# A change to a kernel

A Trainium2 kernel in raw Bass. Each change is traced through the code before it is run; then its result is given, and at the end why.

## The inputs

From the reference program:

~~~python
D_MODEL = 1024
BATCH = 1
SEQ = 256
DEPTH = 1
HEAD_DIM = 64
ATTN_GROUPS = ((128, 1), (512, 4), (2048, 16))
N_GROUPS = len(ATTN_GROUPS)
ATTN_HEADS_PER_GROUP = 4
ATTN_GROUP_WIDTH = ATTN_HEADS_PER_GROUP * HEAD_DIM
Q_BLOCK = 128
ROPE_THETA = 10000.0
RWKV_HEADS = 8
RWKV_WIDTH = RWKV_HEADS * HEAD_DIM
DECAY_LORA = 32
ICLR_LORA = 32
GATE_LORA = 96
RWKV_GN_EPS = 64e-5
D_FF = 4 * D_MODEL
PLE_DIM = 256
NORM_EPS = 1e-6
ATTN_QKV_COLS = 3 * N_GROUPS * ATTN_GROUP_WIDTH
RWKV_SPLITS = (RWKV_WIDTH, 2 * RWKV_WIDTH, 3 * RWKV_WIDTH,
               3 * RWKV_WIDTH + DECAY_LORA, 3 * RWKV_WIDTH + DECAY_LORA + ICLR_LORA)
RWKV_COLS = 3 * RWKV_WIDTH + DECAY_LORA + ICLR_LORA + GATE_LORA
GATE_COLS = 2 * D_MODEL
IN_COLS = ATTN_QKV_COLS + RWKV_COLS + GATE_COLS
SB_HEADS = 4
DSA_HEADS = 4
NSA_HEADS = 4
BRANCH_WIDTH = 4 * HEAD_DIM
IDX_HEADS = 4
IDX_DIM = 64
DSA_TOPK = 256
CMP_LEN = 32
CMP_STRIDE = 16
CMP_HIDDEN = 128
SEL_LEN = 64
SEL_TOPN = 16
WINDOW = 512
def setup_inputs(seed=0):
    out = dict(first_inputs(seed))
    for name, value in second_inputs(seed + 1).items():
        if name != "x":
            out[name + "_2"] = value
    return out
def setup_inputs(seed=0):
    import zlib
    import numpy as np
    out = dict(_drawn_inputs(seed))
    spreads = {}
    factors = {'rwkv_k_k': 6.16,
     'rwkv_k_a': 3.393,
     'rwkv_ln_w': 3.925,
     'rwkv_ln_b': 4.059,
     'mix_post_norm': 3.843,
     'ffn_pre_norm': 4.05,
     'ffn_post_norm': 4.598,
     'ple_post_norm': 4.829,
     'norm_mix_2': 3.307,
     'cmp_pos_k_2': 8.0,
     'cmp_w1_k_2': 3.588,
     'cmp_w2_k_2': 3.198,
     'cmp_pos_v_2': 6.583,
     'norm_mem_q_2': 8.0,
     'norm_mem_kv_2': 8.0,
     'norm_ffn_2': 2.813}
    for name, (base, spread) in spreads.items():
        noise = np.random.default_rng([zlib.crc32(name.encode()), seed]).standard_normal(out[name].shape)
        drawn = base * np.exp(spread * noise) if base else spread * noise
        out[name] = __import__('jax').numpy.asarray(drawn.astype(out[name].dtype))
    for name, factor in factors.items():
        out[name] = (out[name] * factor).astype(out[name].dtype)
    return out
~~~

## The kernel

This version passes the check below. Parts that the changes do not touch are left out, as marked.

~~~python
from contextlib import ExitStack
import math
import numpy as np
import concourse.bass as bass
from concourse import mybir
F32 = mybir.dt.float32
ALU = mybir.AluOpType
ACT = mybir.ActivationFunctionType
AX = mybir.AxisListType.X
NEG = -1e30
TAKEN = -3e38
EPS = 1e-6
# ... lines 13 to 26 left out
VEC = [("mix_pre_norm", 8), ("rwkv_mu", 14), ("rwkv_w0", 4), ("rwkv_a0", 4), ("rwkv_k_k", 4), ("rwkv_k_a", 4),
       ("rwkv_r_k", 4), ("rwkv_ln_w", 4), ("rwkv_ln_b", 4), ("ffn_pre_norm", 8), ("norm_mix_2", 8),
       ("norm_mem_q_2", 8), ("norm_mem_kv_2", 8), ("norm_ffn_2", 8), ("pos", 32)]
VOFF = {}
for _name, _n in VEC:
    VOFF[_name] = sum(n for m, n in VEC[:len(VOFF)])
def shape_constants():
# ... lines 34 to 42 left out
    same = r // 64 == s // 64
# ... lines 44 to 60 left out
    for t in range(2):
        keep = n <= r + 128 * t
        c[:, C_CMA + 15 * t:C_CMA + 15 * (t + 1)] = np.where(keep, 0, NEG)
        c[:, C_CMM + 15 * t:C_CMM + 15 * (t + 1)] = keep
    inv = np.float32(10000.0) ** (-np.arange(0, 64, 2, dtype=np.float32) / np.float32(64))
    ang = (np.arange(256, dtype=np.float32)[None, :] * inv[:, None]).astype(np.float32)
    cos, sin = np.cos(ang), np.sin(ang)
    c[:, C_COS:C_COS + 256] = np.tile(cos, (4, 1))
    c[:, C_SIN:C_SIN + 256] = np.tile(sin, (4, 1))
    c[0:64, C_COSC:C_COSC + 256] = np.tile(cos, (2, 1))
# ... lines 71 to 76 stand in the diff
    def wait(self, toks):
        for t in toks:
            if t is None or len(t) == 0:
                continue
            if isinstance(t, list) or not isinstance(t[0], str):
                self.wait(t)
            elif self.seen.get(t[0], 0) < t[2]:
                self.seen[t[0]] = t[2]
                self.todo.append(lambda e, t=t: e.wait_ge(t[1], t[2]))
    def __call__(self, fn, toks, signal=True):
        self.wait(toks)
        if signal:
            self.n += 1
            self.todo.append(lambda e: fn(e).then_inc(self.sem[1], 1))
            return (self.sem[0], self.sem[1], self.n)
# ... lines 92 to 96 left out
class Banks:
    def __init__(self, banks):
        self.free = [(b, None) for b in banks]
    def get(self):
# ... lines 101 to 107 stand in the diff
        PSUM = ctx.enter_context(nc.psum_tensor("psum", [128, 8, 512], F32))
        NARENA = 52700
        arena = ctx.enter_context(nc.sbuf_tensor("arena", [128, NARENA], F32))
        PE, V, S, G = [Engine(sem(n)) for n in ("s_pe", "s_dve", "s_act", "s_pool")]
        SP = Engine(None)
        def view(off, n):
            return arena[:, off:off + n]
        def view3(off, a, b):
            return arena[:, off:off + a * b].rearrange("p (a b) -> p a b", a=a)
        def bc(ap, n):
            return ap.unsqueeze(2).broadcast_to([ap.shape[0], ap.shape[1], n])
        def rep(ap, n):
            return ap.unsqueeze(1).broadcast_to([ap.shape[0], n, ap.shape[1]])
        def tt(E, o, a, b, op, *toks):
            return E(lambda e: e.tensor_tensor(o, a, b, op), toks)
        def ts(E, o, a, s1, s2, op0, op1, *toks):
            if op1 is None:
                return E(lambda e: e.tensor_scalar(o, a, s1, None, op0), toks)
            return E(lambda e: e.tensor_scalar(o, a, s1, s2, op0, op1), toks)
        def stt(o, a, s, b, op0, op1, *toks):
            return V(lambda e: e.scalar_tensor_tensor(out=o, in0=a, scalar=s, in1=b, op0=op0, op1=op1), toks)
        def cp(E, o, a, *toks):
            if E is S:
                return S(lambda e: e.activation(o, a, ACT.Copy), toks)
            return E(lambda e: e.tensor_copy(o, a), toks)
        def act(o, a, f, *toks, bias=0.0, scale=1.0, accum=None):
            if accum is None:
                return S(lambda e: e.activation(o, a, f, bias=bias, scale=scale), toks)
            return S(lambda e: e.activation(o, a, f, bias=bias, scale=scale, accum_out=accum), toks)
# ... lines 137 to 140 left out
        def mset(E, o, v, *toks):
            return E(lambda e: e.memset(o, v), toks)
        def mm(o, l, r, start, stop, *toks, sig=False):
            return PE(lambda e: e.matmul(o, l, r, start=start, stop=stop), toks, signal=sig)
        def tr(o, a, *toks, sig=False):
            n = a.shape[0]
            b = a.base_partition()
            idn = arena[b:b + n, OC + C_ID + b:OC + C_ID + b + n]
            return PE(lambda e: e.transpose(o, a, idn), toks, signal=sig)
        dma_count = {}
        def dma(E, o, a, sm, *toks):
            E.wait(toks)
# ... lines 153 to 164 stand in the diff
            o = small_at[0]
            small_at[0] += n
            assert small_at[0] <= OU, "small"
            return arena[:, o:o + n]
        uT = view3(OU, 8, 256)
        ident = view(OC + C_ID, 128)
        def const(off, n):
            return arena[:, OC + off:OC + off + n]
        def vec(name, i, n=1, p=128):
            o = OV + VOFF[name] + i
            return arena[0:p, o:o + n]
        ring_sem = [sem(f"s_w{i}") for i in range(NR)]
        ring_free = [None] * NR
        ring_at = [0]
        def wload(pieces):
            n = ring_at[0] % NR
            ring_at[0] += 1
            slot = view(OR + 2048 * n, 2048)
            tok = None
            for put, src in pieces:
                tok = dma(SP, put(slot), src, ring_sem[n], ring_free[n])
            ring_free[n] = [(None,)]
            return n, slot, tok
        def wfree(n, *toks):
            ring_free[n] = list(toks)
        def wcols(W, c0, w, k0, nk, d0, width):
            src = W[128 * k0:128 * (k0 + nk), c0:c0 + w].rearrange("(k p) n -> p k n", p=128)
            return (lambda s: s[:, 0:nk * width].rearrange("p (k n) -> p k n", k=nk)[:, :, d0:d0 + w], src)
# ... lines 193 to 217 stand in the diff
                yield
        def gemm_t(slots, lhs, dep, banks, w, K):
            k = 0
            for pieces, nk in slots:
                wn, slot, wt = wload(pieces)
                w3 = slot[:, 0:nk * w].rearrange("p (k n) -> p k n", k=nk)
                for kk in range(nk):
                    for i in range(2):
                        b, bt = banks[i]
                        t = mm(b[:, 0:w], lhs[:, k, 128 * i:128 * i + 128], w3[:, kk, :], k == 0, k == K - 1,
                               dep, wt, bt, sig=(kk == nk - 1 and i == 1))
                    k += 1
                    if kk % 2 == 1:
                        yield
                wfree(wn, t)
            return t
# ... lines 234 to 285 stand in the diff
            b2, bt = PB.get()
            t_r = mm(b2[:, 0:256 * n], const(C_ROT, 128), zs, True, True, t_z, bt, sig=True)
            t_s = tt(V, dst, halves(b2)[:, 0:n, :], rep(sin, n), ALU.mult, t_r)
            PB.put(b2, t_s)
            t_d = tt(G, dst, dst, t1, ALU.add, t_s, t_c)
            return [t_z], t_d
        def drive(main, *turns):
            turns, k, more = list(turns), 0, True
            while more or turns:
# ... lines 295 to 299 left out
                if turns:
# ... lines 301 to 304 left out
                    except StopIteration:
                        k %= len(turns)
                        turns = [x for x in turns[k:] + turns[:k] if x is not g]
                        k = 0
        def alone(g):
            while True:
                try:
# ... lines 312 to 354 stand in the diff
            P + 15360 + 1024 * i for i in range(10)] + [P + 26624, P + 27648, P + 28672, P + 29696]
        ZS = [view3(oQ + 514 * i, 2, 257) for i in range(2)]
        D = [view3(oQ + 1028 + 512 * i, 2, 256) for i in range(2)]
        t_zs0 = [mset(G, z[:, :, 0:1], 0.0) for z in ZS]
        w_in = A["w_in"][0]
        zprev = [None, None]
        t_zm = {}
        def evac_rwkv(bank, n, tok):
            b = n % 2
            z, d = ZS[b], D[b]
            if n < 6:
                ps = [(128, 0, 2)]
            else:
                ps = [(64, 0, 1), (96, 1, 1)]
            frees, last = [], None
            for p, j, m in ps:
                t1 = cp(S, z[0:p, j:j + m, 1:257], halves(bank)[0:p, j:j + m, :], tok, zprev[b], t_zs0)
                frees.append(t1)
                t2 = tt(G, d[0:p, j:j + m, :], z[0:p, j:j + m, 0:256], z[0:p, j:j + m, 1:257], ALU.subtract, t1, zprev[b])
                for q in range(m):
                    c = 2 * n + j + q
                    last = stt(zm[0:p, c, :], d[0:p, j + q, :], vec("rwkv_mu", c, 1, p), z[0:p, j + q, 1:257],
                               ALU.mult, ALU.add, t2)
                    t_zm[c] = last
            zprev[b] = last
            return frees
        B0 = 2304
        plan = [([(B0 + 256 * n, 256, 0)], [128, 128]) for n in range(6)]
        plan = plan[2:4] + plan[0:2] + plan[4:6]
# ... lines 384 to 390 stand in the diff
        o_attn = view3(NARENA - 512, 2, 256)
        o_rwkv = view3(P + 13824, 4, 256)
        E4, CS, CSC, Q4, Qi, Qx, A4, KK, KM = [view(o, 1024) for o in (oE, oCS, oCSC, oQ, oQi, oQx, oA, oKK, oKM)]
        G4, BON = view(oG, 1024), view(oBON, 1024)
        TMP = view(oBK, 1024)
# ... lines 396 to 414 left out
        rw = {}
        def rwkv_side():
# ... lines 417 to 444 left out
            wfree(lo_n, (PE.sem[0], PE.sem[1], PE.n))
# ... lines 446 to 515 left out
            Y, YC = view(R + 1024, 512), view(R + 1536, 512)
# ... lines 517 to 743 left out
        side = rwkv_side()
# ... lines 745 to 757 left out
        mT = view3(P + 4096, 8, 256)
        tm = [view3(P + 8704 + 512 * i, 2, 256) for i in range(4)]
        t_m = {}
        mfree = [None] * 4
        def evac_up1(bank, n, tok):
            t = tt(V, mT[:, 2 * n:2 * n + 2, :], halves(bank), gates[:, 2 * n:2 * n + 2, :], ALU.mult, tok, t_gate)
            t_m[n] = t
            return [t]
        def evac_up2(bank, n, tok):
            t = tt(V, tm[n], halves(bank), gates[:, 8 + 2 * n:10 + 2 * n, :], ALU.mult, tok, t_gate)
            t_m[n] = tt(G, mT[:, 2 * n:2 * n + 2, :], mT[:, 2 * n:2 * n + 2, :], tm[n], ALU.add, t, t_m[n])
            return [t]
        wide = [([(256 * n, 256, 0)], [128, 128]) for n in range(4)]
        alone(gemm_f(A["w_attn_up"][0], wide, 2, evac_up1, o_attn, rw["attn"]))
# ... lines 772 to 803 stand in the diff
        def evac_relu2(bank, n, tok):
            t = act(rl[n % 2], halves(bank), ACT.Relu, tok, rlf[n % 2])
            t2 = tt(V, hid[:, 2 * n:2 * n + 2, :], halves(bank), rl[n % 2], ALU.mult, t)
# ... lines 807 to 901 stand in the diff
        t_rc, t_qa, rprev2 = {}, [], [None, None]
        t_vt2 = []
        def evac_a(bank, n, tok):
            if n < 2:
                t = cp(S, QA[:, 2 * n:2 * n + 2, :], halves(bank), tok)
# ... lines 907 to 918 left out
        plan2 = [([(0, 256, 0)], [128, 128]), ([(256, 256, 0)], [128, 128]), ([(768, 256, 0)], [128, 128]),
                 ([(1152, 256, 0)], [128, 128]), ([(1476, 256, 0)], [128, 128]),
# ... lines 921 to 926 stand in the diff
        wsc, g12 = small(8), small(24)
        for i in range(2):
            b = banks[i][0]
            fr = [cp(S, vt[:, i, 0:256], b[:, 0:256], t)]
            fr.append(act(g12[:, 12 * i:12 * i + 12], b[:, 448:460], ACT.Sigmoid, t))
            for d in range(2):
                fr.append(cp(V, vt[:, i, 256:640].rearrange("p (n d v) -> p n d v", n=3, d=2)[:, :, d, :],
                             b[:, 256:448].rearrange("p (n v) -> p n v", n=3), t, fr[1]))
# ... lines 935 to 941 stand in the diff
            SPL = view(P + 27688, 1536)
            TM = view(P + 29224, 1536)
# ... lines 944 to 947 left out
            for par in range(2):
                half = slice(64 * par, 64 * par + 64)
# ... lines 950 to 957 left out
                ta = stt(zz[:, :, 0:256], halves(b0), 0.125, rep(st[:, 0:256], 2), ALU.mult, ALU.add, t)
# ... lines 959 to 1012 left out
        def turn4(E, eT, W, te, pool, et_free, toks=None):
# ... lines 1014 to 1030 left out
        def dsa():
# ... lines 1032 to 1035 left out
            E = view3(W0 + 1856, 4, 256)
# ... lines 1037 to 1086 left out
        def nsa():
# ... lines 1088 to 1143 left out
            E = view3(P + 9216, 4, 256)
# ... lines 1145 to 1208 left out
        mT = view3(P + 17920, 8, 256)
        tm = [view3(P + 19968 + 512 * i, 2, 256) for i in range(4)]
        t_m = {}
        tmr = [None] * 4
        def evac_up(br):
            def f(bank, n, tok):
                g = gate2[:, 8 * br + 2 * n:8 * br + 2 * n + 2, :]
                m = mT[:, 2 * n:2 * n + 2, :]
                if br == 0:
                    t_m[n] = t = tt(V, m, halves(bank), g, ALU.mult, tok, t_g2)
                    return [t]
                t = tt(V, tm[n], halves(bank), g, ALU.mult, tok, tmr[n])
                t_m[n] = tmr[n] = tt(G, m, m, tm[n], ALU.add, t, t_m[n])
                return [t]
# ... lines 1223 to 1239 stand in the diff
        def evac_mq(bank, n, tok):
            t_mq.append(cp(S, mq, halves(bank), tok))
            return [t_mq[-1]]
        alone(gemm_f(A["w_mem_q_2"][0], [([(0, 256, 0)], [128, 128])], 8, evac_mq, uT, t_u))
        t_om = []
        def mem_side(i):
            o = P + 11776 + 2048 * i
            E, eT = view3(o, 4, 256), view(o + 1024, 1024)
# ... lines 1248 to 1250 left out
            banks = [pool.get() for _ in range(2)]
            te = []
# ... lines 1253 to 1265 left out
            _, tT = turn4(E, eT, 256, te, pool, None)
            yield
            e4 = eT.rearrange("p (j h t) -> p j h t", j=2, h=4)
            for par in range(2):
                half = slice(64 * par, 64 * par + 64)
                bank, bt = pool.get()
                for hh in range(2):
                    h = 2 * hh + par
                    for j in range(2):
                        t = mm(bank[half, 128 * hh:128 * hh + 128], memV[:, j, 64 * h:64 * h + 64], e4[:, j, h, :], j == 0, j == 1,
                               tT, t_mv, bt, sig=(j == 1))
                t = cp(S, oM[half, :, 128 * i:128 * i + 128], bank[half, 0:256].rearrange("p (h t) -> p h t", h=2), t)
                pool.put(bank, t)
# ... lines 1279 to 1287 stand in the diff
        t_hid = []
        def evac_swiglu(bank, n, tok):
            a, b = bank[:, 0:256], bank[:, 256:512]
            s_ = sl[n % 2]
            t = act(s_, a, ACT.Sigmoid, tok, slf[n % 2])
            t = tt(V, s_, s_, a, ALU.mult, t)
            t = tt(V, hid[:, n, :], s_, b, ALU.mult, t)
            slf[n % 2] = t
# ... lines 1296 to 1315 stand in the diff
            SP.run(e)
        @block.gpsimd
        def _(e):
            G.run(e)
        @block.scalar
        def _(e):
            S.run(e)
        @block.tensor
        def _(e):
            PE.run(e)
        @block.vector
        def _(e):
# ... lines 1328 to 1334 left out
def kernel(**inputs):
# ... lines 1336 to 1340 left out
    arrays, args = {}, {}
    for name in _INS:
        a = _np.ascontiguousarray(inputs[name])
        arrays[f"in_{name}_dram"] = a
        args[name] = nc.dram_tensor(f"in_{name}_dram", a.shape, _mybir.dt.from_np(a.dtype), kind="ExternalInput").ap()
    c = shape_constants()
# ... lines 1347 to 1352 stand in the diff
~~~

## The check

Each version is built for the chip and then run in the instruction-level simulator with its race detector on. The run must end, and the outputs must be finite and agree with the reference within bounds. A version can fail by a data race, a semaphore race, a deadlock, NaN or inf, wrong values, a read of memory that it has not written, or a refusal by the build. The simulator fills memory that was never written with NaN and refuses most reads of bytes that still belong to an earlier tile. The race detector takes semaphore waits and drains, with what follows from them, as order. Queue order serves between TensorE's matmuls and transposes, except in the row-tile case below; on another engine it does not order a compute instruction's write after an earlier compute instruction's read, whatever the distance. It also counts as data races, when nothing orders them, two engines on one PSUM bank and 32-partition quadrant, reads included; two matmuls from different row tiles of one tiling mode into one bank and quadrant; and two Pool instructions in which different Q7 cores both read or both write the same 16 partitions, the cores being counted from each operand's start partition. A wait on an engine's compute instruction covers its earlier compute instructions. Most reads of SBUF or PSUM bytes last written under another tensor's name are refused, padding included.

## Change 1, to the kernel above

~~~diff
--- before.py
+++ after.py
@@ -71,6 +71,22 @@
     c[64:128, C_COSC:C_COSC + 256] = 1
     c[0:64, C_SINC:C_SINC + 256] = np.tile(sin, (2, 1))
     return c
+def vectors(inputs):
+    v = np.zeros((128, 128), np.float32)
+    for name, n in VEC[:-1]:
+        a, o = np.asarray(inputs[name]).reshape(-1), VOFF[name]
+        if name == "rwkv_mu":
+            v[:, o:o + 12] = a[:1536].reshape(12, 128).T
+            v[0:64, o + 12] = a[1536:1600]
+            v[0:96, o + 13] = a[1600:1696]
+        else:
+            v[:, o:o + n] = a.reshape(n, 128).T
+    o = VOFF["pos"]
+    v[0:64, o:o + 32] = np.asarray(inputs["cmp_pos_k_2"])[0].T
+    v[64:128, o:o + 32] = np.asarray(inputs["cmp_pos_v_2"])[0].T
+    return v
+def p_by_features(inputs):
+    return np.ascontiguousarray(np.asarray(inputs["p"])[0, 0].T.reshape(2, 128, 256).transpose(1, 0, 2))
 class Engine:
     def __init__(self, sem):
         self.sem, self.n, self.todo, self.seen = sem, 0, [], {}
@@ -101,7 +117,7 @@
         return self.free.pop(0)
     def put(self, bank, *toks):
         self.free.append((bank, list(toks)))
-def program(nc, A, consts, out):
+def program(nc, A, consts, vecs, pt, out):
     with ExitStack() as ctx:
         def sem(name):
             return (name, ctx.enter_context(nc.semaphore(name)))
@@ -153,12 +169,13 @@
             dma_count[sm[0]] = dma_count.get(sm[0], 0) + 16
             E.todo.append(lambda e: e.dma_start(o, a).then_inc(sm[1], 16))
             return (sm[0], sm[1], dma_count[sm[0]])
-        NR = 7
+        NR = 6
         OR, OC = 0, NR * 2048
         OV = OC + C_END
         OS = OV + 128
         OU = OS + 512
-        P = OU + 2048
+        OPE = OU + 2048
+        P = OPE + 2048
         small_at = [OS]
         assert P + 30720 <= NARENA - 512, (P, NARENA)
         def small(n):
@@ -193,25 +210,53 @@
         PG = Banks([PSUM[:, i, :] for i in (0, 1)])
         PA = Banks([PSUM[:, i, :] for i in (2, 3, 4)])
         PB = Banks([PSUM[:, i, :] for i in (5, 6, 7)])
+        class P4:
+            @staticmethod
+            def get():
+                return (PG if PG.free else PA).get()
+            @staticmethod
+            def put(bank, *toks):
+                (PG if len(PG.free) < 2 else PA).put(bank, *toks)
         def halves(bank):
             return bank.rearrange("p (a b) -> p a b", a=2)
         def quarters(bank):
             return bank.rearrange("p (a b) -> p a b", a=4)
-        def gemm_f(W, plan, K, evac, rhs, dep, pool=None):
+        def gemm_f(W, plan, K, evac, rhs, dep, head=0, pool=None):
+            def load(n):
+                wn, slot, wt = wload([wcols(W, c0, w, 0, K, d0, 256) for c0, w, d0 in plan[n][0]])
+                return wn, slot[:, 0:K * 256].rearrange("p (k n) -> p k n", k=K), wt
             pool = pool or PG
-            for n, (pieces, widths) in enumerate(plan):
-                wn, slot, wt = wload([wcols(W, c0, w, 0, K, d0, 256) for c0, w, d0 in pieces])
-                w3 = slot[:, 0:K * 256].rearrange("p (k n) -> p k n", k=K)
+            if head:
+                got = []
+                for n in range(head):
+                    got.append((load(n), pool.get()))
+                last = [None] * head
+                for i in range(2):
+                    for n in range(head):
+                        (wn, w3, wt), (bank, bt) = got[n]
+                        off = 0
+                        for j, m in enumerate(plan[n][1]):
+                            for k in range(K):
+                                o = 256 * j + 128 * i
+                                last[n] = mm(bank[0:m, o:o + 128], w3[:, k, off:off + m], rhs[:, k, 128 * i:128 * i + 128],
+                                             k == 0, k == K - 1, dep[i], wt, bt, sig=(k == K - 1))
+                            off += 128 if m == 128 else m
+                            yield
+                        if i == 1:
+                            wfree(wn, last[n])
+                            pool.put(bank, *evac(bank, n, last[n]))
+            for n in range(head, len(plan)):
+                wn, w3, wt = load(n)
                 bank, bt = pool.get()
                 off = 0
-                for j, m in enumerate(widths):
+                for j, m in enumerate(plan[n][1]):
                     for k in range(K):
                         t = mm(bank[0:m, 256 * j:256 * j + 256], w3[:, k, off:off + m], rhs[:, k, :], k == 0, k == K - 1,
                                dep, wt, bt, sig=(k == K - 1))
                         if K == 8 and k == 3:
                             yield
                     off += 128 if m == 128 else m
-                    if j + 1 < len(widths):
+                    if j + 1 < len(plan[n][1]):
                         yield
                 wfree(wn, t)
                 pool.put(bank, *evac(bank, n, t))
@@ -234,52 +279,64 @@
         def rstd(ss, o, n, eps, *toks):
             t = ts(V, o, ss, 1.0 / n, eps, ALU.mult, ALU.add, *toks)
             return tt(G, o, o, mh.broadcast_to([128, o.shape[1]]), ALU.pow, t)
-        def norm_t(src, xn, gname, dst, toks, gain=True):
-            ss, rs = small(2), small(2)
+        def norm_x(i, src, xn, ss, rs, *toks):
+            t = act(xn[:, i, :], src[:, i, :], ACT.Square, *toks, accum=ss)
+            t = rstd(ss, rs, 1024, EPS, t)
+            return ts(V, xn[:, i, :], src[:, i, :], rs, None, ALU.mult, None, t)
+        def turn_x(i, x, gname, dst, t):
             last = []
-            for i in range(2):
-                if gain:
-                    t = act(xn[:, i, :], src[:, i, :], ACT.Square, toks[i], accum=ss[:, i:i + 1])
-                    t = rstd(ss[:, i:i + 1], rs[:, i:i + 1], 1024, EPS, t)
-                    t = ts(V, xn[:, i, :], src[:, i, :], rs[:, i:i + 1], None, ALU.mult, None, t)
-                    x = xn
+            for b in range(2):
+                bank, bt = PB.get()
+                for c in range(4):
+                    tp = tr(bank[:, 128 * c:128 * c + 128], x[:, i, 512 * b + 128 * c:512 * b + 128 * c + 128],
+                            t, bt, sig=(c == 3))
+                o = dst[:, 4 * b:4 * b + 4, 128 * i:128 * i + 128]
+                if gname is None:
+                    te = cp(S, o, quarters(bank), tp)
                 else:
-                    t, x = toks[i], src
-                for b in range(2):
-                    bank, bt = PB.get()
-                    for c in range(4):
-                        tp = tr(bank[:, 128 * c:128 * c + 128], x[:, i, 512 * b + 128 * c:512 * b + 128 * c + 128],
-                                t, bt, sig=(c == 3))
-                    o = dst[:, 4 * b:4 * b + 4, 128 * i:128 * i + 128]
-                    if gain:
-                        te = tt(V, o, quarters(bank), bc(vec(gname, 4 * b, 4), 128), ALU.mult, tp)
-                    else:
-                        te = cp(S, o, quarters(bank), tp)
-                    PB.put(bank, te)
-                    last.append(te)
-                    yield
+                    te = tt(V, o, quarters(bank), bc(vec(gname, 4 * b, 4), 128), ALU.mult, tp)
+                PB.put(bank, te)
+                last.append(te)
+                yield
             return last
-        def post_norm(y, gname, h, hsrc, toks, htoks, tmp):
-            wn, slot, wt = wload([(lambda s: s[:, 0:1024], A[gname].rearrange("a n -> (a n)").partition_broadcast(128))])
-            ss, rs = small(4), small(2)
-            done, read = [], []
-            for i in range(2):
-                for n in range(2):
-                    t = act(tmp[:, i, 512 * n:512 * n + 512], y[i][n], ACT.Square, toks[i][n],
-                            accum=ss[:, 2 * i + n:2 * i + n + 1])
-                t = tt(V, rs[:, i:i + 1], ss[:, 2 * i:2 * i + 1], ss[:, 2 * i + 1:2 * i + 2], ALU.add, t)
-                t = rstd(rs[:, i:i + 1], rs[:, i:i + 1], 1024, EPS, t)
-                r = []
-                for n in range(2):
-                    c = slice(512 * n, 512 * n + 512)
-                    t2 = stt(tmp[:, i, c], y[i][n], rs[:, i:i + 1], slot[:, c], ALU.mult, ALU.mult, t, wt)
-                    r.append(t2)
-                    t3 = tt(G, h[:, i, c], hsrc[:, i, c], tmp[:, i, c], ALU.add, t2, htoks)
-                done.append(t3)
-                read.append(r)
-                yield
-            wfree(wn, t2)
-            return done, read
+        def norm_t(i, src, xn, gname, dst, *toks):
+            t = norm_x(i, src, xn, small(1), small(1), *toks)
+            yield
+            return (yield from turn_x(i, xn, gname, dst, t))
+        def gain_load(gname):
+            a = A[gname].rearrange("a n -> (a n)") if gname != "norm_final_2" else A[gname]
+            return wload([(lambda s: s[:, 0:1024], a.partition_broadcast(128))])
+        def post_norm(i, y, gain, h, hsrc, tmp, t, *toks):
+            _, slot, wt = gain
+            ss, rs = small(2), small(1)
+            for n in range(2):
+                tq = act(tmp[:, i, 512 * n:512 * n + 512], y[n], ACT.Square, t, accum=ss[:, n:n + 1])
+            tq = tt(V, rs, ss[:, 0:1], ss[:, 1:2], ALU.add, tq)
+            tq = rstd(rs, rs, 1024, EPS, tq)
+            r = []
+            for n in range(2):
+                c = slice(512 * n, 512 * n + 512)
+                r.append(stt(tmp[:, i, c], y[n], rs, slot[:, c], ALU.mult, ALU.mult, tq, wt))
+            return tt(V, h[:, i, :], hsrc[:, i, :], tmp[:, i, :], ALU.add, r, toks), r
+        def beside(main, side, lag):
+            res = [None, None]
+            live = [True, True]
+            def step(q, g):
+                if live[q]:
+                    try:
+                        next(g)
+                    except StopIteration as e:
+                        live[q], res[q] = False, e.value
+            step(1, side)
+            n = 0
+            while live[0]:
+                step(0, main)
+                n += 1
+                if n > lag:
+                    step(1, side)
+            while live[1]:
+                step(1, side)
+            return res
         def rope(bank, n, tok, dst, cos, sin, zs, t1, prev):
             t_z = cp(S, zs, halves(bank)[:, 0:n, :], tok, prev)
             t_c = tt(G, t1, zs, rep(cos, n), ALU.mult, t_z, prev)
@@ -312,43 +369,46 @@
                     next(g)
                 except StopIteration as e:
                     return e.value
-        s_i, s_c, s_x, s_v = sem("s_i"), sem("s_c"), sem("s_x"), sem("s_v")
+        s_i, s_c, s_x, s_v, s_p = sem("s_i"), sem("s_c"), [sem("s_x0"), sem("s_x1")], sem("s_v"), sem("s_p")
         mh = small(1)
         t_mh = mset(G, mh, -0.5)
         x_sb = view3(P + 24576, 2, 1024)
         xn = view3(P + 26624, 2, 1024)
         x_d = A["x"][0].rearrange("(i p) d -> p i d", p=128)
-        t_x = [dma(SP, x_sb[:, i, :], x_d[:, i, :], s_x) for i in range(2)]
-        t_x = [t_x[1], t_x[1]]
+        pT = view3(P + 21504, 2, 256)
+        t_p = dma(SP, pT, pt, s_p)
+        ple_n, ple_w, t_pw = wload([wcols(A["w_ple"][0], 0, 1024, 0, 2, 0, 1024)])
+        t_x = [dma(S, x_sb[:, i, :], x_d[:, i, :], s_x[i]) for i in range(2)]
         t_id = dma(S, const(0, 128), consts[:, 0:128], s_i)
-        vrow = view(P, 128)
-        t0 = mset(G, vrow, 0.0)
-        for name, n in VEC[:-1]:
-            o = VOFF[name]
-            src = A[name]
-            if name == "rwkv_mu":
-                dma(S, vrow[o:o + 12, :], src[0, 0:1536].rearrange("(c p) -> c p", p=128), s_v, t0)
-                dma(S, vrow[o + 12:o + 13, 0:64], src[0:1, 1536:1600], s_v)
-                dma(S, vrow[o + 13:o + 14, 0:96], src[0:1, 1600:1696], s_v)
-                continue
-            flat = src.rearrange("a h d -> (a h d)") if name == "rwkv_r_k" else src.rearrange("a n -> (a n)")
-            dma(S, vrow[o:o + n, :], flat.rearrange("(c p) -> c p", p=128), s_v, t0)
-        o = VOFF["pos"]
-        dma(S, vrow[o:o + 32, 0:64], A["cmp_pos_k_2"][0], s_v)
-        t_vr = dma(S, vrow[o:o + 32, 64:128], A["cmp_pos_v_2"][0], s_v)
+        t_v = dma(S, view(OV, 128), vecs, s_v)
         t_c = dma(S, const(128, C_END - 128), consts[:, 128:C_END], s_c)
-        bank, bt = PB.get()
-        tp = tr(bank[:, 0:128], vrow, t_vr, t_id, sig=True)
-        t_v = cp(V, view(OV, 128), bank[:, 0:128], tp)
-        PB.put(bank, t_v)
-        PE.wait([t_c])
-        V.wait([t_c])
-        S.wait([t_v])
-        G.wait([t_c, t_v])
         omka = small(4)
         G.wait([t_mh])
+        V.wait([t_v])
         t_omka = ts(V, omka, vec("rwkv_k_a", 0, 4), -1.0, 1.0, ALU.mult, ALU.add, t_v)
-        t_u = alone(norm_t(x_sb, xn, "mix_pre_norm", uT, t_x))
+        pE = view3(OPE, 2, 1024)
+        t_pe = []
+        def ple_in():
+            w3 = ple_w.rearrange("p (k n) -> p k n", k=2)
+            for i in range(2):
+                for n in range(2):
+                    b, bt = PA.get()
+                    for k in range(2):
+                        t = mm(b, pT[:, k, 128 * i:128 * i + 128], w3[:, k, 512 * n:512 * n + 512], k == 0, k == 1, t_p, t_pw,
+                               bt, sig=(k == 1))
+                    t_pe.append(cp(S, pE[:, i, 512 * n:512 * n + 512], b, t))
+                    PA.put(b, t_pe[-1])
+                    yield
+            wfree(ple_n, t)
+        n0 = norm_t(0, x_sb, xn, "mix_pre_norm", uT, t_x[0])
+        n1 = norm_t(1, x_sb, xn, "mix_pre_norm", uT, t_x[1])
+        next(n0)
+        next(n1)
+        alone(ple_in())
+        PE.wait([t_id])
+        t_u = [alone(n0)]
+        PE.wait([t_c])
+        S.wait([t_v])
         R = P + 11776
         zm = view3(R, 14, 256)
         oE, oCS, oCSC, oQ, oQi, oQx, oA, oKK, oKM, oAR, oG, oBON, oVT, oBK = [
@@ -384,7 +444,17 @@
         order = [2, 3, 0, 1, 4, 5]
         plan = [([(B0 + 1536, 160, 0)], [64, 96])] + plan
         order = [6] + order
-        alone(gemm_f(w_in, plan, 8, lambda b, n, t: evac_rwkv(b, order[n], t), uT, t_u))
+        t_u.append([])
+        def norm1():
+            t_u[1] += yield from n1
+        zg = gemm_f(w_in, plan, 8, lambda b, n, t: evac_rwkv(b, order[n], t), uT, t_u, head=2)
+        nn = norm1()
+        for _ in range(2):
+            next(zg)
+        alone(nn)
+        alone(zg)
+        V.wait([t_c])
+        G.wait([t_c, t_v])
         lo_n, lo, t_lo = wload([
             (lambda s: s[0:32, 0:512], A["rwkv_w2"][0]), (lambda s: s[32:64, 0:512], A["rwkv_a2"][0]),
             (lambda s: s[0:96, 512:1024], A["rwkv_g2"][0])])
@@ -772,32 +842,58 @@
         alone(gemm_f(A["w_rwkv_up"][0], wide, 4, evac_up2, o_rwkv, rw["out"]))
         H = view3(P + 7168, 2, 1024)
         XN = view3(P + 9216, 2, 1024)
-        def full(W, lhs, dep, K, pools):
-            got = [[None] * 2 for _ in range(2)]
-            t = None
-            for n in range(2):
-                banks = [pools[n].get() for _ in range(2)]
-                slots = [([wcols(W, 512 * n, 512, k, min(4, K - k), 0, 512)], min(4, K - k)) for k in range(0, K, 4)]
-                t = yield from gemm_t(slots, lhs, dep, banks, 512, K)
-                for i in range(2):
-                    got[i][n] = (banks[i][0], t, pools[n])
-            return got
-        def finish(got, read):
-            for i in range(2):
-                for n in range(2):
-                    got[i][n][2].put(got[i][n][0], read[i][n])
-        def proj_norm(W, lhs, dep, K, gname, hsrc, htoks):
-            got = alone(full(W, lhs, dep, K, (PG, PA)))
-            done, read = alone(post_norm([[g[0] for g in r] for r in got], gname, H, hsrc, [[g[1] for g in r] for r in got],
-                                         htoks, XN))
-            finish(got, read)
-            return done
+        def full(W, lhs, dep, K):
+            slots = [wload([wcols(W, 512 * n, 512, k, min(4, K - k), 0, 512)]) for k in range(0, K, 4) for n in range(2)]
+            def block(i):
+                banks = [PG.get(), PA.get()]
+                for q, (wn, slot, wt) in enumerate(slots):
+                    n, k0 = q % 2, 4 * (q // 2)
+                    nk = min(4, K - k0)
+                    w3 = slot[:, 0:512 * nk].rearrange("p (k n) -> p k n", k=nk)
+                    b, bt = banks[n]
+                    for kk in range(nk):
+                        k = k0 + kk
+                        t = mm(b, lhs[:, k, 128 * i:128 * i + 128], w3[:, kk, :], k == 0, k == K - 1,
+                               dep[i], wt, bt, sig=(kk == nk - 1))
+                        if kk % 2:
+                            yield
+                    if i == 1:
+                        wfree(wn, t)
+                return [b for b, _ in banks], t
+            return block(0), block(1)
+        def unbank(y, *r):
+            PG.put(y[0], r)
+            PA.put(y[1], r)
+        def seam(i, y, t, gain, hsrc, gname, *toks):
+            th, r = post_norm(i, y, gain, H, hsrc, XN, t, *toks)
+            unbank(y, r)
+            if gname is None:
+                yield
+                return (yield from turn_x(i, H, None, uT, th)), th
+            tn = norm_x(i, H, XN, small(1), small(1), th)
+            yield
+            return (yield from turn_x(i, XN, gname, uT, tn)), th
+        def seam_add(i, y, t, gname, *toks):
+            r = [tt(V, H[:, i, 512 * n:512 * n + 512], H[:, i, 512 * n:512 * n + 512], y[n], ALU.add, t, toks) for n in range(2)]
+            unbank(y, r)
+            tn = norm_x(i, H, XN, small(1), small(1), r)
+            yield
+            return (yield from turn_x(i, XN, gname, uT, tn)), r[1]
+        def late(dep, hs, i, g):
+            a, b = yield from g
+            dep[i] += a
+            hs[i].append(b)
         xr = view3(P + 19968, 2, 1024)
         s_xr = sem("s_xr")
         t_xr = dma(SP, xr, x_d, s_xr, rw["out"], t_m[3])
-        t_h = proj_norm(A["w_out"][0], mT, [t_m[n] for n in range(4)], 8, "mix_post_norm", xr, [t_xr, t_m[3]])
+        gain = gain_load("mix_post_norm")
+        t_u, t_h = [[], []], [[], []]
+        t_mm = [t_m[n] for n in range(4)]
+        g0, g1 = full(A["w_out"][0], mT, [t_mm, t_mm], 8)
+        y0, t = alone(g0)
+        (y1, t1), _ = beside(g1, late(t_u, t_h, 0, seam(0, y0, t, gain, xr, "ffn_pre_norm", t_xr, t_m[3])), 6)
+        s1 = late(t_u, t_h, 1, seam(1, y1, t1, gain, xr, "ffn_pre_norm", t_xr, t_m[3]))
         hid = view3(P + 11776, 32, 256)
-        t_u = alone(norm_t(H, XN, "ffn_pre_norm", uT, t_h))
         t_hid = []
         rl = [view3(P + 512 * i, 2, 256) for i in range(2)]
         rlf = [None, None]
@@ -807,95 +903,64 @@
             rlf[n % 2] = t2
             t_hid.append(t2)
             return [t2]
-        alone(gemm_f(A["w_ff_in"][0], [([(256 * n, 256, 0)], [128, 128]) for n in range(16)], 8, evac_relu2, uT, t_u))
+        beside(gemm_f(A["w_ff_in"][0], [([(256 * n, 256, 0)], [128, 128]) for n in range(16)], 8, evac_relu2, uT, t_u,
+                      head=4, pool=P4), s1, 5)
+        wfree(gain[0], t_h)
         def down(W, lhs, dep, K):
             banks = [[PG.get(), PA.get()] for _ in range(2)]
-            for k0 in range(0, K, 2):
-                wn, slot, wt = wload([wcols(W, 0, 1024, k0, 2, 0, 1024)])
+            def part(i, k0, slot, wt):
                 w3 = slot.rearrange("p (k n) -> p k n", k=2)
                 for kk in range(2):
                     k = k0 + kk
-                    for i in range(2):
-                        for n in range(2):
-                            b, bt = banks[i][n]
-                            t = mm(b, lhs[:, k, 128 * i:128 * i + 128], w3[:, kk, 512 * n:512 * n + 512], k == 0, k == K - 1,
-                                   dep[k // 2], wt, bt, sig=(kk == 1 and i == 1 and n == 1))
+                    for n in range(2):
+                        b, bt = banks[i][n]
+                        t = mm(b, lhs[:, k, 128 * i:128 * i + 128], w3[:, kk, 512 * n:512 * n + 512], k == 0, k == K - 1,
+                               dep[k // 2], wt, bt, sig=(kk == 1 and n == 1))
+                return t
+            for k0 in range(0, K - 8, 2):
+                wn, slot, wt = wload([wcols(W, 0, 1024, k0, 2, 0, 1024)])
+                part(0, k0, slot, wt)
+                wfree(wn, part(1, k0, slot, wt))
+            tail = [(k0, wload([wcols(W, 0, 1024, k0, 2, 0, 1024)])) for k0 in range(K - 8, K, 2)]
+            for k0, (wn, slot, wt) in tail:
+                t = part(0, k0, slot, wt)
+            def second():
+                for k0, (wn, slot, wt) in tail:
+                    t = part(1, k0, slot, wt)
+                    wfree(wn, t)
                     yield
-                wfree(wn, t)
-            return [[(banks[i][n][0], t, (PG, PA)[n]) for n in range(2)] for i in range(2)]
-        def after(got, gname):
-            done, read = alone(post_norm([[g[0] for g in r] for r in got], gname, H, H, [[g[1] for g in r] for r in got],
-                                         None, XN))
-            finish(got, read)
-            return done
-        s_p = sem("s_p")
-        pT = view3(P + 2048, 2, 256)
-        ptok = view3(P + 2560, 2, 256)
-        pE = view3(P + 3072, 2, 1024)
-        t_p = dma(SP, ptok, A["p"][0, 0].rearrange("(i p) d -> p i d", p=128), s_p, t_h)
-        def ple_in():
-            bank, bt = PB.get()
-            for c in range(2):
-                for i in range(2):
-                    t = tr(bank[:, 256 * c + 128 * i:256 * c + 128 * i + 128], ptok[:, i, 128 * c:128 * c + 128], t_p, bt,
-                           sig=(c == 1 and i == 1))
-            t_pT = cp(S, pT, halves(bank), t)
-            PB.put(bank, t_pT)
-            wn, slot, wt = wload([wcols(A["w_ple"][0], 0, 1024, 0, 2, 0, 1024)])
-            w3 = slot.rearrange("p (k n) -> p k n", k=2)
+                return [b for b, _ in banks[1]], t
+            return [b for b, _ in banks[0]], t, second()
+        t_hT, t_h = [[], []], [[], []]
+        gain = gain_load("ffn_post_norm")
+        y0, t, g1 = down(A["w_ff_out"][0], hid, t_hid, 32)
+        (y1, t1), _ = beside(g1, late(t_hT, t_h, 0, seam(0, y0, t, gain, H, None)), 2)
+        s1 = late(t_hT, t_h, 1, seam(1, y1, t1, gain, H, None))
+        g0, g1 = full(A["w_ple_gate"][0], uT, t_hT, 8)
+        (z0, t), _ = beside(g0, s1, 5)
+        wfree(gain[0], t_h)
+        gain = gain_load("ple_post_norm")
+        t_u, t_h2 = [[], []], [[], []]
+        def ple_seam(i, z, t):
             te = []
             for n in range(2):
-                for i in range(2):
-                    b, bt = PB.get()
-                    for k in range(2):
-                        t = mm(b, pT[:, k, 128 * i:128 * i + 128], w3[:, k, 512 * n:512 * n + 512], k == 0, k == 1, t_pT, wt, bt,
-                               sig=(k == 1))
-                    te.append(cp(S, pE[:, i, 512 * n:512 * n + 512], b, t))
-                    PB.put(b, te[-1])
-                    yield
-            wfree(wn, t)
-            return te
-        got = alone(down(A["w_ff_out"][0], hid, t_hid, 32))
-        t_pe = alone(ple_in())
-        t_h = after(got, "ffn_post_norm")
-        hT = uT
-        t_hT = alone(norm_t(H, XN, None, hT, t_h, gain=False))
-        got = alone(full(A["w_ple_gate"][0], hT, t_hT, 8, (PG, PA)))
-        te = [[None] * 2 for _ in range(2)]
-        for i in range(2):
-            for n in range(2):
-                b, t, pool = got[i][n]
                 c = slice(512 * n, 512 * n + 512)
-                t = act(XN[:, i, c], b, ACT.Sigmoid, t)
-                pool.put(b, t)
-                te[i][n] = tt(V, pE[:, i, c], pE[:, i, c], XN[:, i, c], ALU.mult, t, t_pe)
-        t_h, _ = alone(post_norm([[pE[:, i, 512 * n:512 * n + 512] for n in range(2)] for i in range(2)], "ple_post_norm",
-                                 H, H, te, None, XN))
-        mem_sb = view3(P + 11776, 2, 1024)
-        mem_n = view3(P + 13824, 2, 1024)
-        memT = view3(P + 15872, 8, 256)
-        memK = view3(P + 25128, 2, 256)
-        memV = view3(P + 25640, 2, 256)
-        s_m = sem("s_m")
-        t_mem = dma(SP, mem_sb, A["mem_2"][0].rearrange("(i p) d -> p i d", p=128), s_m, t_hT)
-        t_mT = alone(norm_t(mem_sb, mem_n, "norm_mem_kv_2", memT, [t_mem, t_mem]))
-        t_mk, t_mv = [], []
-        def evac_mk(bank, n, tok):
-            t_mk.append(cp(S, memK, halves(bank), tok))
-            return [t_mk[-1]]
-        w_kv = A["w_mem_kv_2"][0]
-        alone(gemm_f(w_kv, [([(0, 256, 0)], [128, 128])], 8, evac_mk, memT, t_mT))
-        banks = [PG.get() for _ in range(2)]
-        t = alone(gemm_t([([wcols(w_kv, 256, 256, 0, 8, 0, 256)], 8)], memT, t_mT, banks, 256, 8))
-        for i in range(2):
-            t_mv.append(cp(S, memV[:, i, :], banks[i][0][:, 0:256], t))
-            PG.put(banks[i][0], t_mv[-1])
-        t_u = alone(norm_t(H, XN, "norm_mix_2", uT, t_h))
+                ta = act(XN[:, i, c], z[n], ACT.Sigmoid, t, t_hT, t_h)
+                te.append(tt(V, pE[:, i, c], pE[:, i, c], XN[:, i, c], ALU.mult, ta, t_pe))
+            unbank(z, ta)
+            th, _ = post_norm(i, [pE[:, i, 0:512], pE[:, i, 512:1024]], gain, H, H, XN, te, ta)
+            tn = norm_x(i, H, XN, small(1), small(1), th)
+            yield
+            return (yield from turn_x(i, XN, "norm_mix_2", uT, tn)), th
+        (z1, t1), _ = beside(g1, late(t_u, t_h2, 0, ple_seam(0, z0, t)), 7)
+        s1 = late(t_u, t_h2, 1, ple_seam(1, z1, t1))
         w2in = A["w_in_2"][0]
         gate2 = view3(P + 11776, 24, 256)
         RC = view3(P + 17920, 11, 256)
         QA = view3(P + 20736, 4, 256)
         vt = view3(P + 21760, 2, 660)
+        memK = view3(P + 25128, 2, 256)
+        memV = view3(P + 25640, 2, 256)
         rz = [view3(P + 23080 + 1024 * i, 2, 256) for i in range(2)]
         rt = [view3(P + 23592 + 1024 * i, 2, 256) for i in range(2)]
         oC = view3(P, 6, 256)
@@ -921,6 +986,8 @@
                  (dup(1024, 0) + dup(1408, 128), [128, 128]), (dup(1860, 0) + dup(1988, 128), [128, 128]),
                  ([(1732, 128, 0)], [128])]
         VP = [(512, 256, 0), (1088, 64, 256), (1924, 64, 320), (2052, 76, 384), (1472, 4, 460)]
+        beside(gemm_f(w2in, plan2, 8, evac_a, uT, t_u, head=4, pool=P4), s1, 5)
+        wfree(gain[0], t_h2)
         banks = [PG.get() for _ in range(2)]
         slots = [([wcols(w2in, c0, w, k, 4, d0, 464) for c0, w, d0 in VP], 4) for k in (0, 4)]
         t = alone(gemm_t(slots, uT, t_u, banks, 464, 8))
@@ -935,7 +1002,6 @@
             fr.append(ts(V, wsc[:, 4 * i:4 * i + 4], b[:, 460:464], 0.0625, None, ALU.mult, None, t))
             PG.put(b, fr)
             t_vt2 += fr
-        alone(gemm_f(w2in, plan2, 8, evac_a, uT, t_u))
         t_oc = {0: [], 1: [], 2: []}
         def stick():
             Z = view(P + 26152, 1536)
@@ -1223,17 +1289,34 @@
             return f
         for br in range(3):
             alone(gemm_f(A["w_up_2"][0, br], wide, 2, evac_up(br), oC[:, 2 * br:2 * br + 2, :], t_oc[br]))
-        def add_h(got, done):
+        mem_sb = view3(P + 26152, 2, 1024)
+        mem_n = view3(P + 28200, 2, 1024)
+        memT = view3(P + 22016, 8, 256)
+        s_m = sem("s_m")
+        t_mem = dma(SP, mem_sb, A["mem_2"][0].rearrange("(i p) d -> p i d", p=128), s_m, t_oc[0], t_oc[1], t_oc[2])
+        t_mT = [[], []]
+        def mem_norm():
             for i in range(2):
-                for n in range(2):
-                    b, t, pool = got[i][n]
-                    c = slice(512 * n, 512 * n + 512)
-                    t = tt(V, H[:, i, c], H[:, i, c], b, ALU.add, t, done)
-                    pool.put(b, t)
-            return [t, t]
-        got = alone(full(A["w_out_2"][0], mT, [t_m[n] for n in range(4)], 8, (PG, PA)))
-        t_h = add_h(got, None)
-        t_u = alone(norm_t(H, XN, "norm_mem_q_2", uT, t_h))
+                t_mT[i] += yield from norm_t(i, mem_sb, mem_n, "norm_mem_kv_2", memT, t_mem, t_oc[0], t_oc[1], t_oc[2])
+        t_mm = [t_m[n] for n in range(4)]
+        g0, g1 = full(A["w_out_2"][0], mT, [t_mm, t_mm], 8)
+        (y0, t), _ = beside(g0, mem_norm(), 3)
+        t_u, t_h = [[], []], [[], []]
+        (y1, t1), _ = beside(g1, late(t_u, t_h, 0, seam_add(0, y0, t, "norm_mem_q_2", t_h2)), 6)
+        s1 = late(t_u, t_h, 1, seam_add(1, y1, t1, "norm_mem_q_2", t_h2))
+        t_mk, t_mv = [], []
+        def evac_mk(bank, n, tok):
+            t_mk.append(cp(S, memK, halves(bank), tok))
+            return [t_mk[-1]]
+        w_kv = A["w_mem_kv_2"][0]
+        def mem_kv():
+            yield from gemm_f(w_kv, [([(0, 256, 0)], [128, 128])], 8, evac_mk, memT, t_mT)
+            banks = [PG.get() for _ in range(2)]
+            t = yield from gemm_t([([wcols(w_kv, 256, 256, 0, 8, 0, 256)], 8)], memT, t_mT, banks, 256, 8)
+            for i in range(2):
+                t_mv.append(cp(S, memV[:, i, :], banks[i][0][:, 0:256], t))
+                PG.put(banks[i][0], t_mv[-1])
+        beside(mem_kv(), s1, 5)
         mq = view3(P + 17920, 2, 256)
         oM = view3(P + 18432, 2, 256)
         t_mq = []
@@ -1279,9 +1362,11 @@
                 t_om.append(t)
             yield
         drive(mem_side(0), mem_side(1))
-        got = alone(full(A["w_mem_o_2"][0], oM, t_om, 2, (PG, PA)))
-        t_h = add_h(got, None)
-        t_u = alone(norm_t(H, XN, "norm_ffn_2", uT, t_h))
+        t_u, t_h2 = [[], []], [[], []]
+        g0, g1 = full(A["w_mem_o_2"][0], oM, [t_om, t_om], 2)
+        y0, t = alone(g0)
+        (y1, t1), _ = beside(g1, late(t_u, t_h2, 0, seam_add(0, y0, t, "norm_ffn_2", t_h)), 99)
+        s1 = late(t_u, t_h2, 1, seam_add(1, y1, t1, "norm_ffn_2", t_h))
         hid = view3(P + 11776, 22, 256)
         sl = [view(P + 256 * i, 256) for i in range(2)]
         slf = [None, None]
@@ -1296,20 +1381,22 @@
             if n % 2:
                 t_hid.append(t)
             return [t]
-        alone(gemm_f(A["w_ffn_in_2"][0], [([(128 * n, 128, 0), (2816 + 128 * n, 128, 128)], [128, 128]) for n in range(22)],
-                     8, evac_swiglu, uT, t_u))
-        got = alone(down(A["w_ffn_out_2"][0], hid, t_hid, 22))
-        t_h = add_h(got, None)
-        wn, slot, wt = wload([(lambda s: s[:, 0:1024], A["norm_final_2"].partition_broadcast(128))])
+        beside(gemm_f(A["w_ffn_in_2"][0], [([(128 * n, 128, 0), (2816 + 128 * n, 128, 128)], [128, 128]) for n in range(22)],
+                      8, evac_swiglu, uT, t_u, head=4, pool=P4), s1, 5)
+        gain = gain_load("norm_final_2")
+        y0, t, g1 = down(A["w_ffn_out_2"][0], hid, t_hid, 22)
         s_out = sem("s_out")
-        ss, rs = small(2), small(2)
         o_d = out[0].rearrange("(i p) d -> p i d", p=128)
-        for i in range(2):
-            t = act(XN[:, i, :], H[:, i, :], ACT.Square, t_h, accum=ss[:, i:i + 1])
-            t = rstd(ss[:, i:i + 1], rs[:, i:i + 1], 1024, EPS, t)
-            t = stt(XN[:, i, :], H[:, i, :], rs[:, i:i + 1], slot[:, 0:1024], ALU.mult, ALU.mult, t, wt)
-            t_o = dma(SP, o_d[:, i, :], XN[:, i, :], s_out, t)
-        SP.wait([t_o])
+        def final(i, y, t):
+            ss, rs = small(1), small(1)
+            r = [tt(V, H[:, i, 512 * n:512 * n + 512], H[:, i, 512 * n:512 * n + 512], y[n], ALU.add, t, t_h2) for n in range(2)]
+            t = act(XN[:, i, :], H[:, i, :], ACT.Square, r, accum=ss)
+            t = rstd(ss, rs, 1024, EPS, t)
+            t = stt(XN[:, i, :], H[:, i, :], rs, gain[1][:, 0:1024], ALU.mult, ALU.mult, t, gain[2])
+            return dma(SP, o_d[:, i, :], XN[:, i, :], s_out, t)
+        final(0, y0, t)
+        y1, t1 = alone(g1)
+        SP.wait([final(1, y1, t1)])
         block = ctx.enter_context(nc.Block())
         @block.sync
         def _(e):
@@ -1347,6 +1434,9 @@
     arrays["consts_dram"] = c
     consts = nc.dram_tensor("consts_dram", c.shape, _mybir.dt.float32, kind="ExternalInput").ap()
     out = nc.dram_tensor("out_0_dram", (1, 256, 1024), _mybir.dt.float32, kind="ExternalOutput").ap()
-    program(nc, args, consts, out)
+    arrays["vecs_dram"], arrays["pt_dram"] = vectors(inputs), p_by_features(inputs)
+    vecs = nc.dram_tensor("vecs_dram", (128, 128), _mybir.dt.float32, kind="ExternalInput").ap()
+    pt = nc.dram_tensor("pt_dram", (128, 2, 256), _mybir.dt.float32, kind="ExternalInput").ap()
+    program(nc, args, consts, vecs, pt, out)
     r = _run(nc, [arrays], core_ids=[0])
     return r.results[0]["out_0_dram"]
~~~

### Trace

1. Hunks in the diff's order.
 - `vectors` and `p_by_features` build two new DRAM inputs; `program` takes `vecs, pt`.
 - `NR` goes from 7 to 6; `OPE`, 2048 words, is added before `P`.
 - `P4` draws from PG (banks 0, 1) and PA (banks 2, 3, 4). `gemm_f` gains `head`: that many slots and banks are taken before the first matmul.
 - `norm_t` is split by token block; `gain_load`, `post_norm(i, ...)` and `beside` are new.
 - Start-up: direct loads of `vecs` and `pt`; `ple_in` moves to the front.
 - `full` loads all slots at the call and returns two block generators; `seam`, `seam_add` and `late` are new.
 - `down` keeps four tail slots; FFN, PLE and mix norms go through `beside`.
 - The `w_in_2` order changes; memory norm and K/V move after `w_up_2`, in other arena ranges; the end uses `gain_load("norm_final_2")`.

2. Space. The ring shrinks by one slot, 7 x 2048 to 6 x 2048 words, and `OPE` adds 2048 words. So `P = OPE + 2048` keeps its value, and the assert on `P + 30720` sees the same number. `pE` as 2 x 1024 words fills `OPE` exactly. Closed.

3. Start-up. `V.wait([t_v])` precedes the V reads of `OV`. `PE.wait([t_id])` precedes the first transpose, which reads only the 128 identity columns. `ple_in` waits `t_p, t_pw`. The two `x` halves now have separate semaphores `s_x0`, `s_x1`, each waited at 16. `wfree(ple_n, t)` comes before the next `wload` printed, that of `zg`. Closed.

4. `zg` with `head=2`. Does block 1 read `dep[1]` before it is filled? Each `next(zg)` stops at a yield inside i=0, n=0; `alone(nn)` then runs `t_u[1] += yield from n1`, which extends the same list object. The block-1 matmuls are emitted only by the following `alone(zg)`. Closed by that order. The rwkv side's use of the smaller ring lies partly in left-out lines, so it carries no weight.

5. How the ring protects a slot. `wload` takes `n = ring_at[0] % NR`, waits on `ring_free[n]`, then sets `ring_free[n] = [(None,)]`. Only `wfree` puts real tokens back. If a slot comes round before its `wfree` has been called, `wait` meets `(None,)`: its first element is no string, so it recurses, meets `None`, and continues. No wait is emitted and nothing refuses the reuse. So every holder must call `wfree` before the sixth later `wload`.

6. First seam. Let `gain_load("mix_post_norm")` take ring index a.
 - `full(A["w_out"]...)` with K = 8 loads, at the call, k = 0, 4 for n = 0, 1: indices a+1 to a+4.
 - `g0` and `g1` run, and `g1` frees these four. The gain slot is not freed; `wfree(gain[0], t_h)` stands after the next `beside`.
 - That `beside` first steps `s1`, which emits block 1's `post_norm`, whose `stt` reads `slot[:, c]` of the gain. Then `gemm_f(..., head=4)` runs `load(n)` for n = 0 to 3 before any matmul: indices a+5, a+6, a+7, a+8.
 - Modulo 6, a+6 is a: the gain slot. `ring_free` there is still `[(None,)]`.

7. Might SP hold an earlier wait that orders this load after the gain's readers? The loads a+1 to a+5 wait on the frees of earlier users of those slots, which were emitted before `full`'s matmuls. `t_xr` waits `rw["out"], t_m[3]`. The free tokens of a+1 to a+4 set by `g1` are awaited only by loads a+7 onward, after the bad one. None of SP's earlier waits comes from `t_h` or from the `stt` tokens `r`, since those depend on the w_out matmuls. So SP may issue the w_ff_in load for n = 1 while the w_out projection is still running.

8. What that load touches. Its destination is all 2048 words of the slot, in the pattern k = 8 by 256 columns; the gain occupies words 0 to 1023. It writes bytes that the `mix_post_norm` DMA wrote, with no wait on that DMA's semaphore. It also writes bytes that the V `scalar_tensor_tensor` of block 0 and block 1 read, with no wait on V. The Trainium skill's DMA page says that two DMAs through the same engine or queue are not ordered, and that only the full completion semaphore gives the order. Write after write and write after read are both open.

9. The semaphore too: both DMAs increment `ring_sem[a mod 6]`, and the gain's readers wait for the earlier count. With both possibly in flight, the later DMA's increments can fill the wait; the same skill page warns of two in-flight DMAs sharing one semaphore. That is a second fault at the same spot. The memory writes of the second DMA come before its increments, so the overlapping bytes meet first.

10. Does it recur? `gain_load("ffn_post_norm")` at index b precedes `down` with K = 32. `range(0, 24, 2)` makes 12 loads, b+1 to b+12, then four tail loads. Loads b+6 and b+12 land on the gain slot; b+6 has no wait. Here `seam(0, ...)` is emitted after twelve slots have been consumed, so its `stt` would read w_ff_out weights as gains: wrong values as well. `gain_load("norm_final_2")` before `down` with K = 22 has the same shape: 7 + 4 = 11 loads, the sixth on the gain.

11. Remaining places.
 - Banks at the first FFN: `unbank` for block 0 and block 1 is emitted before `P4.get` is called four times, so two PG banks and PA banks are free, with tokens. Closed.
 - `dep[1]` of the FFN `gemm_f`: i = 0 makes 4 x 2 x 8 = 64 yields and the side steps after lag 5, so block 1's transposes are emitted in time.
 - Memory: `mem_sb` (P+26152 to 28200), `mem_n` (to 30248) and `memT` (P+22016 to 24064) wait on all three `t_oc` lists, and the `tm` of `w_up_2` ends at P+22016. No overlap with that `tm` shown.
 - The new operands of `seam` adds run on V with one PSUM input; Pool is given only SBUF.

12. Weighing. The ring reuse of step 6 follows from printed lines on every schedule: index a+6 against `NR = 6`, with `wfree` emitted later. It is first met as an unordered DMA write over the gain slot. The semaphore overlap of step 9 is the nearest rival, because it arises from the same pair of DMAs; the wrong gains of step 10 come later. The forecast is a failure by a data race.

Verdict before the run: it fails with a data race (chance of passing: 4 in 100).

### Result

The version failed with a data race.

~~~text
RaceCondition: Single-core race (core 0)
WRITE(arena) without proper synchronization with prior op WRITE(arena) that updates s_w4 to 96, but this WRITE only waited on s_w4 >= 80. Both are SDMA packets (numbered per (queue, engine) ring, over the whole run, in the order their producers registered them): prior is packets on HWDGE queue of SP (qSPDynamicHW) engines 0,1,2,3,4,5,6,7,8,9,10,11,12,13,14,15 (#38 on engine 0); current is packets on HWDGE queue of SP (qSPDynamicHW) engines 0,1,2,3,4,5,6,7,8,9,10,11,12,13,14,15 (#44 on engine 0): same ring (engine 0), but no packet from #38 up to (not including) #44 carries DMB or WB, and a bit [cut]
Prior Instruction I-119 :  SP DMACopy wait:S[s_pe]>=226 out=[dt.float32@arena_set+8192:[[52700, 128], [1, 1024]]] in=[dt.float32@in_mix_post_norm_dram_set:[[0, 128], [1, 1024]]] queue=qSPDynamicHW mode=Copy oob_is_err=True cce_op=AluOpType.bypass single_packet=False ant_dge_precooked=True  update:S[s_w4]+=16
Current Instruction I-130 :  SP DMACopy out=[dt.float32@arena_set+8192:[[52700, 128], [256, 8], [1, 256]]] in=[dt.float32@in_w_ff_in_dram_set+256:[[4096, 128], [524288, 8], [1, 256]]] queue=qSPDynamicHW mode=Copy oob_is_err=True cce_op=AluOpType.bypass single_packet=False ant_dge_precooked=True  update:S[s_w4]+=16
~~~

## Trying a fix

Step 6 found it. I-119 loads the gain into slot 4 (8192 = 4 x 2048); I-130, the second w_ff_in load, refills it without waiting for `s_w4` to reach 96. `wload` must pass over held slots; that also mends step 10's two places.

~~~diff
--- before.py
+++ after.py
@@ -195,4 +195,7 @@
         ring_at = [0]
         def wload(pieces):
+            assert any(f != [(None,)] for f in ring_free), "ring"
+            while ring_free[ring_at[0] % NR] == [(None,)]:
+                ring_at[0] += 1
             n = ring_at[0] % NR
             ring_at[0] += 1
~~~

A slot still marked `[(None,)]` is skipped, so each load waits on tokens left by a real `wfree`. In the printed code at most five slots are held at once: one gain with four slots of `full`, of the tail, or of `head=4`; six suffice. A left-out holder that never frees would trip the assert. The larger risk is a fault after the first FFN, which the race hid; the printed waits there appear to chain through PE. Chance of passing: 80 in 100.

The patched version passed the check.

The pass confirms that skipping held slots cures the fault; the patched version was not run on a chip. It gives up one ring slot of prefetch while a gain is held. "step 10's two places" misses a third: `ple_post_norm` is also held past six loads, n = 5 of `plan2` being the sixth; the skip covers it. "would trip the assert" is too strong: one unfreed slot stays skipped, and the assert fails only when all six are held. "each load waits on tokens left by a real `wfree`" leaves out the first load into each slot, which finds `None` and waits on nothing.

## Why change 1 failed

A shared queue does not order two DMAs' writes; as the Trainium skill's DMA page has it, only the full completion semaphore does. Before the change, `post_norm` loaded the gain after the projection's loads and called `wfree` before another load, so the bare `[(None,)]` did no harm there. A chip is exposed too, since weights can replace gains still to be read.

The trace in hindsight. Steps 5 to 8 decided it. The message confirms the reuse of the slot and the unordered write after write; the write after read of step 8 was not shown by the run.

Step 11 is false in "4 x 2 x 8 = 64 yields": the `yield` stands outside the `k` loop, so i = 0 yields 4 x 2 = 8 times. With lag 5 the side steps after main steps 6, 7 and 8, and `late` extends `dep[1]` at step 8, just before i = 1; the conclusion survives without slack. The last item of step 11 holds for `seam_add`, not for `seam`: the add that `seam` makes through `post_norm` reads `hsrc` and `tmp`, both in SBUF.

Steps 9 and 10, the shared semaphore and the `ffn_post_norm` and `norm_final_2` reuse, were not shown by the failing run, which stopped earlier. Step 10 also leaves out `ple_post_norm`. The patched version keeps the gains in the ring and passes over their slots, which closes all of these.

Step 4 left the rwkv side's ring use to omitted lines. Step 1 is too broad in giving the memory K/V other arena ranges: `mem_sb`, `mem_n` and `memT` move, but `memK` and `memV` stay at `P + 25128` and `P + 25640`; the verdict does not rest on it.

To carry over. When a change holds a ring slot across other loads or shrinks the ring, count the loads issued between its `wload` and its `wfree` against the ring size, including loads taken ahead of the first matmul. If the count reaches the ring size, check that the load that comes round to the held slot is ordered after the slot's readers, passes over the slot, or stops the build.
